# A change to a kernel

A Trainium2 kernel in raw Bass. Each change is traced through the code before it is run; then its result is given, and at the end why.

## The inputs

From the reference program:

~~~python
D_MODEL = 1024
BATCH = 1
SEQ = 512
DEPTH = 2
CTX_LEN = 256
GRID_W = 64
HEAD_DIM = 64
N_HEADS = D_MODEL // HEAD_DIM
CONV_CH = D_MODEL // 2
FOURIER_CH = D_MODEL // 2
FOURIER_GROUP = 64
CONV_WIDTH = 3
WIN_ROWS = 8
WIN_COLS = 16
D_FF = 4 * D_MODEL
N_MOD = 6
EPS = 1e-6
N_META = 16
BLOCK = 128
META_PAD = BLOCK - N_META
ROPE_THETA = 10000.0
NORM_EPS = 1e-6
NEG_INF = -1e30
SWA_HEADS = D_MODEL // (2 * HEAD_DIM)
SWA_KV_HEADS = SWA_HEADS // 4
SWA_GROUP = SWA_HEADS // SWA_KV_HEADS
SWA_WINDOW = 128
SWA_WIDTH = SWA_HEADS * HEAD_DIM
SWA_KV_WIDTH = SWA_KV_HEADS * HEAD_DIM
CONV_CHANNELS = D_MODEL // 2
CONV_WIDTH_2 = 31
CONV_LN_EPS = 1e-5
SB_HEADS = D_MODEL // HEAD_DIM
SB_WIDTH = SB_HEADS * HEAD_DIM
AB_SPLITS = (SWA_WIDTH, SWA_KV_WIDTH, SWA_KV_WIDTH, SWA_WIDTH, 2 * CONV_CHANNELS, CONV_CHANNELS)
AB_IN = sum(AB_SPLITS)
AB_MIX = SWA_WIDTH + CONV_CHANNELS
SB_SPLITS = (SB_WIDTH, SB_WIDTH, SB_WIDTH, SB_WIDTH)
SB_IN = sum(SB_SPLITS)
def setup_inputs(seed=0):
    out = dict(first_inputs(seed))
    for name, value in second_inputs(seed + 1).items():
        if name != "x":
            out[name + "_2"] = value
    return out
def setup_inputs(seed=0):
    import zlib
    import numpy as np
    out = dict(_drawn_inputs(seed))
    spreads = {}
    factors = {'norm_mix_g': 3.977,
     'norm_mlp_g': 17.908,
     'na_q_g': 200.0,
     'na_k_g': 200.0,
     'na_rpb': 200.0,
     'ab_sinks_2': 200.0,
     'ab_conv_ln_b_2': 200.0,
     'meta_tokens_2': 5.068,
     'ab_pre_norm_2': 40.083,
     'ab_conv_b_2': 64.0,
     'ab_conv_ln_g_2': 64.0,
     'ab_post_norm_2': 64.0,
     'sb_pre_norm_2': 56.862,
     'sb_post_norm_2': 64.0,
     'ctx': 6.788,
     'c_ctx': 6.223,
     'na_w_qkv': 5.338,
     'na_w_out': 5.375}
    for name, (base, spread) in spreads.items():
        noise = np.random.default_rng([zlib.crc32(name.encode()), seed]).standard_normal(out[name].shape)
        drawn = base * np.exp(spread * noise) if base else spread * noise
        out[name] = __import__('jax').numpy.asarray(drawn.astype(out[name].dtype))
    for name, factor in factors.items():
        out[name] = (out[name] * factor).astype(out[name].dtype)
    return out
~~~

## The kernel

This version passes the check below. Parts that the changes do not touch are left out, as marked.

~~~python
from contextlib import ExitStack
import numpy as np
import concourse.bass as bass
from concourse import mybir
F32 = mybir.dt.float32
F32R = mybir.dt.float32r
ALU = mybir.AluOpType
ACT = mybir.ActivationFunctionType
AX_X = mybir.AxisListType.X
P = 128
D = 1024
KT_D = D // P
NX = 512
NC = 256
NM = 16
N1 = NX + NC
N2 = NX + NM
HD = 64
HEADS = D // HD
GRID_W, GRID_R = 64, NX // 64
# ... lines 21 to 24 left out
TAPS = 31
# ... lines 26 to 29 left out
TW = 1024
SW = 776
RPB_R, RPB_C = 15, 31
RPB_PAD = 32
# ... lines 34 to 39 stand in the diff
    if layer == 1:
        return []
    tiles = [(q, kk) for q in ada_quads(c) for kk in range(4)]
    first = i if c else i - 1
    return tiles[2 * first:2 * first + 2] if first >= 0 else []
ADA_TURN = 1
def ada_after_in1(i):
    tiles = [(4 + q, kk) for q in range(8) for kk in range(4)]
    if i < 2:
        return tiles[0:4 * i]
# ... lines 50 to 57 stand in the diff
            t(("ada", 0, 4 * q + kk))
    for i in range(6):
        t(("dft", i))
# ... lines 61 to 70 left out
    for layer in range(2):
# ... lines 72 to 101 left out
        t(("out4", m))
# ... lines 103 to 108 stand in the diff
def _groups():
    g = GROUPS.append
# ... lines 111 to 122 stand in the diff
        if i == 8:
            g(("adat", 0, 1))
# ... lines 125 to 192 left out
GROUP = {key: i for i, key in enumerate(GROUPS)}
# ... lines 194 to 197 left out
NH = (NX + NM) // 2
VEC = {}
def _vec():
    at = 0
# ... lines 202 to 204 left out
        VEC[name] = (at, n)
        at += n
    return at
NVEC = _vec()
CON = {}
# ... lines 210 to 216 stand in the diff
NCON = _con()
NA_BASE = [0, 8, 24, 32]
NA_KIND = [0, 1, 1, 2]
NA_WIDE = [16, 8, 0]
NA_VT = [(0, 1), (6, 7), (7, 8), (2, 3)]
def build(nc, stream, xT, ctxT, metaT, vecs, consts, d64, ropes, rpb, out):
    with ExitStack() as ctx:
        def sb(name, shape, dt=F32, scope=ctx):
            return scope.enter_context(nc.sbuf_tensor(name, shape, dt))
        def sem(name):
            return ctx.enter_context(nc.semaphore(name))
        def sems(name, n):
            return [sem(f"{name}{i}") for i in range(n)]
        XT = sb("XT", [P, KT_D, N1])
        raw = sb("raw", [P, 4, TW])
        WH = sb("WH", [P, 4, TW], F32R)
        WL = sb("WL", [P, 4, TW], F32R)
        S = sb("S", [P, 4 * SW])
# ... lines 235 to 245 stand in the diff
        def v(name, j=None, n=1):
            at, width = VEC[name]
            return vec[:, at:at + width] if j is None else vec[:, at + j:at + j + n]
        def c_(name):
            at, width = CON[name]
# ... lines 251 to 264 stand in the diff
            OH2 = sb("OH2", [P, KT_D, NX], F32R, s)
            KT1 = sb("KT1", [P, KT_D, N1], F32, s)
# ... lines 267 to 313 left out
        def pair(g):
            q, kind = g % 4, GROUPS[g][0]
            flat = ps[:, 2 * q:2 * q + 2, :].rearrange("p b n -> p (b n)")
            half2 = kind in ("in3", "rot", "lnsum", "pw", "out3", "k4")
            return flat[:, 512 - N2 // 2:512 + N2 // 2] if half2 else flat
        def ada_rows(layer, s):
            return (ada_rows0[:, s, :], FT[:, s, 0:512])[layer]
# ... lines 321 to 337 left out
        half = TAPS // 2 + 1
# ... lines 339 to 348 left out
        SB_LOWER = range(TILE["q4", 1] + 3, TILE["g4", KT_D - 1] + 4)
# ... lines 350 to 365 left out
        def sem(name):
            return ctx.enter_context(nc.semaphore(name))
        def sems(name, n):
            return [sem(f"{name}{i}") for i in range(n)]
        raw_loaded = sems("raw_loaded", 4)
# ... lines 371 to 386 stand in the diff
        rstd_done = sem("rstd_done")
# ... lines 388 to 451 left out
        ones_set = sem("ones_set")
# ... lines 453 to 458 stand in the diff
        NORM_MOD = [(0, 0), (0, 3), (1, 0), (1, 3), None, None]
        X_GROUP = [None, lambda j: GROUP["out1", j], lambda j: GROUP["down", 0, CHUNKS - 1, j],
                   lambda j: GROUP["out2", j], lambda j: GROUP["down", 1, CHUNKS - 1, j], None]
# ... lines 462 to 465 left out
        ROOT, RSTD = small[:, 16:22], small[:, 24:30]
# ... lines 467 to 475 left out
        def mod_col(layer, sec, j, e):
            at = 2 * (KT_D * sec + j) + e
            return mod[layer][:, at:at + 1]
        MLP_N = [N1, NX]
        MLP_H = [(HH1, HL1), (HH3, HL3)]
        MLP_T = [2 * 14, 2 * 8]
        MLP_G = [2 * 14, 2 * 12]
# ... lines 483 to 497 left out
        def last_group(n):
# ... lines 499 to 501 left out
            if kind == "down":
# ... lines 503 to 510 stand in the diff
                return GROUP["qk1", i + 8 * (kind == "k1")]
            return GROUP[TILES[n]]
        block = ctx.enter_context(nc.Block())
# ... lines 514 to 526 stand in the diff
                    sp.wait_ge(bias_done, 3 * (h - 1))
                for r in range(8):
                    at = RPB_PAD + h * RPB_R * RPB_C + r * RPB_C - 16
# ... lines 530 to 536 stand in the diff
            for w in range(4):
                for t in range(6):
                    g = GROUP["v1", w, t]
                    sp.wait_ge(ps_free[g % 4], turn(g) + 1)
            for t in range(3):
                sp.dma_start(V1s[0:64, t, :], V1[64:128, t, :]).then_inc(v_shift, 16)
                sp.dma_start(V1s[64:128, t, :], V1[0:64, t + 1, :]).then_inc(v_shift, 16)
            for h in range(2, HEADS):
# ... lines 545 to 551 stand in the diff
                    sp.wait_ge(x_done_odd, m // 2 + 1)
                else:
                    sp.wait_ge(x_done, KT_D + m // 2 + 1)
                sp.dma_start(out[m * P:(m + 1) * P, :], XT[:, m, 0:NX]).then_inc(stored, 16)
# ... lines 556 to 566 stand in the diff
                    pool.wait_ge(post_t, KT_D * layer + m + 1)
                    nc.gpsimd.tensor_tensor(XT[:, m, 0:n], XT[:, m, 0:n], y[:, m, 0:n], ALU.add).then_inc(x_done, 1)
            def mask_bias(h, kinds):
# ... lines 570 to 573 left out
                for a in kinds:
                    at = 16 - NA_WIDE[a]
                    nc.gpsimd.tensor_tensor(NA_MASKED[h % 2][:, :, a, :], NA_BIAS[h % 2][:, :, at:at + 32],
                                            mask[:, a:a + 1, :].broadcast_to([P, 8, 32]), ALU.add).then_inc(bias_done, 1)
            def rotate(i):
                g = GROUP["rot", i]
                pool.wait_ge(ps_full[g % 4], turn(g) + 1)
                t, dst = (S0, S1)[i % 2][:, 0:N2], KR[:, 0, :] if i == 0 else QR[:, i - 1, :]
                pool.wait_ge(rope_in, 16)
                nc.gpsimd.tensor_tensor(t, t, rope[:, 0, :], ALU.mult).then_inc(rope_cos, 1)
# ... lines 584 to 595 stand in the diff
                    mask_bias(k // 4 + 1, [k % 4])
                pool.wait_ge(r_done, k + 1)
# ... lines 598 to 616 stand in the diff
                pool.wait_ge(r_done, NS + k + 1)
# ... lines 618 to 650 stand in the diff
                nc.scalar.activation(WH[:, slot, :], raw[:, slot, :], ACT.Copy).then_inc(hi_done[slot], 1)
            def ahead(n, q=None, st=0, sg=0):
                if n + AHEAD < NT:
                    upper(n + AHEAD, q, st, sg)
            def full(g, q=None, sg=0):
                act.wait_ge(ps_full[g % 4], turn(g, q, sg) + 1)
            def free(g, q=None, sg=0):
# ... lines 658 to 670 stand in the diff
                    ins = nc.scalar.activation(ROOT[0:rows, a:b], pair(g)[0:rows, a:b], ACT.Sqrt, bias=c_("eps")[0:rows])
                ins.then_inc(ps_free[g % 4], 1)
            def square(r, j):
                n = NORM_N[r]
                wait_x(act, r, j)
                if j >= 3:
# ... lines 677 to 688 stand in the diff
                    t = (S0, S1)[j % 2]
                    if NORM_MOD[r] is None:
                        nc.scalar.activation(hh[:, j, 0:n], t[:, 0:n], ACT.Copy).then_inc(h_hi, 1)
                        continue
                    layer, sec = NORM_MOD[r]
                    if n > NX:
                        nc.scalar.activation(hh[:, j, NX:n], t[:, NX:n], ACT.Identity, bias=mod_col(layer, sec, j, 1))
                    o, i = hh[:, j, 0:NX], t[:, 0:NX]
# ... lines 697 to 703 stand in the diff
                if i < 4:
                    full(g)
                    nc.scalar.activation(FT[:, i, :], pair(g)[:, 0:N1], ACT.Copy).then_inc(ps_free[g % 4], 1)
                elif i % 3 == 1:
# ... lines 708 to 713 left out
                    nc.scalar.activation(S0[:, 0:N1], pair(g)[:, 0:N1], ACT.Copy).then_inc(ps_free[g % 4], 1)
# ... lines 715 to 989 left out
            def sb_side(j):
# ... lines 991 to 1002 left out
                else:
                    at = NH * (kind == "k1")
# ... lines 1005 to 1027 left out
        def _(dve):
            def full(g, q=None, sg=0):
# ... lines 1030 to 1050 stand in the diff
                full(g, q, MLP_G[0])
# ... lines 1052 to 1068 stand in the diff
                if j >= 2:
                    dve.wait_ge(sq_used, 7 * r + j - 1)
                nc.vector.tensor_tensor(S2[:, 0:n], S2[:, 0:n], (S0, S1)[j % 2][:, 0:n], ALU.add).then_inc(sq_used, 1)
# ... lines 1072 to 1076 left out
            def norm(r):
                n = NORM_N[r]
                hh, hl = NORM_H[r]
                if r:
# ... lines 1081 to 1093 stand in the diff
                    if NORM_MOD[r] is None:
                        nc.vector.tensor_tensor(hl[:, j, 0:n], t[:, 0:n], hh[:, j, 0:n].bitcast(F32), ALU.subtract)\
                          .then_inc(h_ready, 1)
                        return
                    if n > NX:
                        nc.vector.scalar_tensor_tensor(hl[:, j, NX:n], t[:, NX:n], mod_col(layer, sec, j, 1),
                                                       hh[:, j, NX:n].bitcast(F32), ALU.add, ALU.subtract)
                    o, i, h = hl[:, j, 0:NX], t[:, 0:NX], hh[:, j, 0:NX]
                    if r == 2:
                        o, i, h = na_order(o), grid(i), na_order(h)
                    nc.vector.scalar_tensor_tensor(o, i, mod_col(layer, sec, j, 0), h.bitcast(F32), ALU.add,
                                                   ALU.subtract).then_inc(h_ready, 1)
# ... lines 1106 to 1111 stand in the diff
                        nc.vector.scalar_tensor_tensor(t[:, 0:n], XT[:, j, 0:n], v(NORM_G[r], j), pair(g)[:, 0:n],
                                                       ALU.mult, ALU.mult).then_inc(tn_done, 1)
                    else:
                        if n > NX:
                            nc.vector.scalar_tensor_tensor(t[:, NX:n], XT[:, j, NX:n], amul[:, 2 * j + 1:2 * j + 2],
# ... lines 1117 to 1123 stand in the diff
                nc.vector.sem_inc(ps_free[g % 4], 1)
            def x_update(g, m, layer, sec, n, q=None, sg=0, order=False):
                full(g, q, sg)
# ... lines 1127 to 1134 left out
            def mixer_out(kind, layer, r, n, order=False):
                for m in range(KT_D):
                    x_update(GROUP[kind, m], m, layer, 2, n, order=order)
# ... lines 1138 to 1151 stand in the diff
            for i in range(16):
                g = GROUP["in1", i]
                j = (i - 4) // 3
                if i >= 4 and i % 3 == 2:
# ... lines 1156 to 1163 left out
                    nc.vector.sem_inc(ps_free[g % 4], 1)
# ... lines 1165 to 1378 left out
                nc.vector.tensor_tensor(s, s, c_("swamask")[0:q, 0:w], ALU.add).then_inc(s_biased, 1)
# ... lines 1380 to 1459 left out
                nc.vector.tensor_tensor(s, s, c_("sbmask"), ALU.add).then_inc(s_biased, 1)
# ... lines 1461 to 1481 left out
            def sb_side(j):
# ... lines 1483 to 1492 left out
                else:
                    at = NH * (kind == "k1")
# ... lines 1495 to 1498 left out
            def sb_lower(j):
# ... lines 1500 to 1502 left out
                elif kind != "k1" and m + 1 < KT_D:
                    n = TILE["q4" if kind == "q" else "k4", m + 1] + 3
                else:
                    return
                slot = n % 4
                dve.wait_ge(hi_done[slot], n // 4 + 1 - ADA_FIRST // 4)
                nc.vector.tensor_tensor(WL[:, slot, :], raw[:, slot, :], WH[:, slot, :].bitcast(F32), ALU.subtract)\
                  .then_inc(lo_done[slot], 1)
            for j in range(NB // 2 + 3):
                if j < NB // 2:
# ... lines 1513 to 1525 left out
            post(1)
# ... lines 1527 to 1533 stand in the diff
            def parts(slot, h):
                return ((WH[:, slot, :], h[0]), (WH[:, slot, :], h[1]), (WL[:, slot, :], h[0]))
# ... lines 1536 to 1539 left out
            def project(g, tile, h, n, depth=KT_D, width=P, col=0, ready=None, q=None, st=0, sg=0):
                weights(tile, q, st)
                empty(g, q, sg)
                for k in range(depth):
                    if ready is not None:
                        ready(k)
                    for i, (w, x) in enumerate(parts(tile % 4, h)):
                        lhs = w[:, k * width + col:k * width + col + P]
                        first, last = k == 0 and i == 0, k == depth - 1 and i == 2
# ... lines 1549 to 1559 stand in the diff
                            for w in ws:
                                for cols in column_parts(n):
                                    ins = nc.tensor.matmul(pair(g)[:, cols], w[:, tile % 4, k * P:(k + 1) * P], x[:, k, cols],
                                                           start=(k == 0 and x is h[0] and w is WH),
                                                           stop=(k == KT_D - 1 and x is h[1]))
                            if k == KT_D - 1 and x is h[1]:
                                ins.then_inc(ps_full[g % 4], 1)
            def plain(g, lhs, rhs, n):
                empty(g)
# ... lines 1569 to 1610 stand in the diff
                    empty(g, q, MLP_G[0])
# ... lines 1612 to 1623 stand in the diff
# ... lines 1624 to 1627 left out
                for t in range((n + P - 1) // P):
                    g = GROUP[kind, w, t]
                    at = min(t * P, n - P)
                    empty(g)
                    for k in range(KT_D):
                        for i, (x, rhs) in enumerate(((h[0], WH), (h[0], WL), (h[1], WH))):
                            nc_last = k == KT_D - 1 and i == 2
                            ins = nc.tensor.matmul(pair(g)[:, 0:256], x[:, k, at:at + P],
# ... lines 1636 to 1660 stand in the diff
            for t in range(6):
# ... lines 1662 to 1666 left out
                ins.then_inc(ps_full[g % 4], 1)
# ... lines 1668 to 1677 left out
                tile = TILE["dft", i]
# ... lines 1679 to 1692 left out
            def mixed(k):
                if k < 4:
                    pe.wait_ge(mix_ready, k + 1)
                else:
                    g = GROUP["dft2", k - 4]
                    pe.wait_ge(ps_free[g % 4], turn(g) + 1)
# ... lines 1699 to 1701 left out
            def mlp_up(layer, c, q):
                r = 1 + 2 * layer
                for i in range(4):
                    if c == 0 and i < 2:
                        if i == 0:
                            project_two([(GROUP["up", layer, 0, j], TILE["up", layer, 0, j], MLP_N[layer]) for j in range(2)],
                                        MLP_H[layer], r)
                    else:
# ... lines 1710 to 1716 stand in the diff
                    pe.wait_ge(hid_ready, count if q is None else count + 8 * q)
# ... lines 1718 to 1825 left out
                        ins = nc.tensor.transpose(pair(g)[0:w, t * P:(t + 1) * P], S1[:, t * P:t * P + w], c_("ident"))
# ... lines 1827 to 1861 left out
                    nc.tensor.transpose(bank[:, i * P:(i + 1) * P], p[:, i * P:(i + 1) * P], c_("ident"))
                nc.tensor.transpose(bank[0:NM, w:w + q], p[0:q, w:w + NM], c_("ident")[0:q, 0:q]).then_inc(pt_full, 1)
# ... lines 1864 to 1949 left out
                    nc.tensor.transpose(ps[:, 4 + e, i * P:(i + 1) * P], a[:, i * P:(i + 1) * P], c_("ident"))
                nc.tensor.transpose(sb_meta(k), a[:, w + NM - P:w + NM], c_("ident")).then_inc(pt_full, 1)
# ... lines 1952 to 1979 left out
def shape_constants():
    f = np.float32
# ... lines 1982 to 1988 stand in the diff
# ... lines 1989 to 1993 left out
    for kind, t in ((0, 0), (1, 1), (2, 3)):
# ... lines 1995 to 2004 left out
    d64 = np.concatenate([np.kron(np.eye(2), np.cos(a)), np.kron(np.eye(2), np.sin(a))], 1) * HD ** -0.5
    half = HD // 2
# ... lines 2007 to 2010 left out
    dft = np.zeros((6, P, TW))
    for n, tiles, first in ((NX, 4, 0), (NC, 2, 4)):
        t = n - 1 - np.arange(n)
        a = 2 * np.pi * (np.outer(t, t) % n) / n
        both = np.concatenate([np.cos(a), -np.sin(a)], 1) * n ** -0.5
# ... lines 2016 to 2021 left out
    consts, d64, ropes, dft = shape_constants()
# ... lines 2023 to 2027 left out
        kind, i = key[0], key[-1]
# ... lines 2029 to 2039 left out
        if kind in ("q1", "k1", "v1"):
# ... lines 2041 to 2045 left out
        if kind in ("q4", "k4", "v4", "g4"):
# ... lines 2047 to 2051 left out
        return np.repeat(col(x), 2, axis=1)
# ... lines 2053 to 2063 left out
        "sinks": np.tile(a["ab_sinks_2"][0][None, :], (P, 1)),
    }
    arrays = {
        "stream": np.stack([tile(key) for key in TILES]),
# ... lines 2068 to 2080 left out
~~~

## The check

Each version is built for the chip and then run in the instruction-level simulator with its race detector on. The run must end, and the outputs must be finite and agree with the reference within bounds. A version can fail by a data race, a semaphore race, a deadlock, NaN or inf, wrong values, a read of memory that it has not written, or a refusal by the build. The simulator fills memory that was never written with NaN and refuses most reads of bytes that still belong to an earlier tile. The race detector takes semaphore waits and drains, with what follows from them, as order. Queue order serves between TensorE's matmuls and transposes, except in the row-tile case below; on another engine it does not order a compute instruction's write after an earlier compute instruction's read, whatever the distance. It also counts as data races, when nothing orders them, two engines on one PSUM bank and 32-partition quadrant, reads included; two matmuls from different row tiles of one tiling mode into one bank and quadrant; and two Pool instructions in which different Q7 cores both read or both write the same 16 partitions, the cores being counted from each operand's start partition. A wait on an engine's compute instruction covers its earlier compute instructions. Most reads of SBUF or PSUM bytes last written under another tensor's name are refused, padding included.

## Change 1, to the kernel above

~~~diff
--- before.py
+++ after.py
@@ -34,6 +34,7 @@
 WIDE = 48
 TILES = []
 ADA_FIRST = 16
+FIRST_QUADS = (0, 2, 1, 3)
 def ada_quads(c):
     return [3 * (c // 2)] if c % 2 == 0 else [3 * (c // 2) + 1, 3 * (c // 2) + 2]
 def ada_after_up(layer, c, i):
@@ -50,8 +51,9 @@
     return tiles[2 * i:2 * i + 2]
 def _order():
     t = TILES.append
-    for m in range(ADA_FIRST):
-        t(("ada", 0, m))
+    for q in FIRST_QUADS:
+        for kk in range(4):
+            t(("ada", 0, 4 * q + kk))
     for i in range(16):
         t(("in1", i))
         for q, kk in ada_after_in1(i):
@@ -103,6 +105,10 @@
 _order()
 TILE = {key: i for i, key in enumerate(TILES)}
 NT = len(TILES)
+def is_ada(n):
+    return TILES[n][0] == "ada"
+def rounded(n):
+    return sum(m % 4 == n % 4 and not is_ada(m) for m in range(n + 1))
 IN1_COLS = [12, 13, 14, 15] + [x for j in range(4) for x in (j, 4 + j, 8 + j)]
 IN3_COLS = [x for j in range(4) for x in (14 + j, 10 + j)] + [4, 0, 1, 2, 3, 5, 6, 7, 8, 9, 18, 19, 20, 21]
 GROUPS = []
@@ -111,12 +117,12 @@
     def norm(r):
         g(("normc", r))
         g(("norm", r))
-    for q in range(4):
-        g(("adaq", 0, q))
+    g(("adaf", 0))
     norm(0)
-    g(("adat", 0, 0))
     for i in range(16):
         g(("in1", i))
+        if i == 1:
+            g(("adaf", 1))
         for q, kk in ada_after_in1(i):
             if kk == 0:
                 g(("adaq", 0, q))
@@ -210,7 +216,7 @@
 def _con():
     at = 0
     for name, n in (("ident", P), ("mean", P), ("lnmean", P), ("headmean", P), ("rot", P), ("namask", 96),
-                    ("swamask", 2 * P), ("sbmask", P), ("eps", 1), ("lneps", 1), ("meta", 1)):
+                    ("swamask", 2 * P), ("sbmask", P), ("eps", 1), ("lneps", 1), ("meta", 1), ("sel", 2)):
         CON[name] = (at, n)
         at += n
     return at
@@ -235,11 +241,8 @@
         vec = sb("vec", [P, NVEC])
         con = sb("con", [P, NCON])
         mod = [sb(f"mod{i}", [P, 96]) for i in range(2)]
-        ada_sum = sb("ada_sum", [P, 32])
         amul = sb("amul", [P, 16])
         sig_c = sb("sig_c", [P, 16])
-        cond = sb("cond", [P, 16])
-        cond4 = sb("cond4", [P, KT_D, 4], F32R)
         small = sb("small", [P, 32])
         qg8 = sb("qg8", [P, 1])
         S0, S1, S2, S3 = (S[:, i * SW:(i + 1) * SW] for i in range(4))
@@ -251,14 +254,21 @@
             return con[:, at:at + width]
         with ExitStack() as s:
             HH1 = sb("HH1", [P, KT_D, N1], F32R, s)
+            with ExitStack() as s2:
+                sb("below_first_rows", [P, 4, N1], F32, s2)
+                first_rows = sb("first_rows", [P, 4, 512], F32, s2)
             HL1 = sb("HL1", [P, KT_D, N1], F32R, s)
+            with ExitStack() as s2:
+                ADA0 = sb("ADA0", [P, ADA_FIRST, TW], F32, s2)
             GH1 = sb("GH1", [P, KT_D, N1], F32R, s)
             with ExitStack() as s2:
                 sb("below_rows", [P, 4, N1], F32, s2)
                 ada_rows0 = sb("ada_rows0", [P, 4, 512], F32, s2)
             GL1 = sb("GL1", [P, KT_D, N1], F32R, s)
             FT = sb("FT", [P, 4, N1], F32, s)
+            sb("beside_ada", [P, ADA_FIRST * TW - 2 * KT_D * N1 - 4 * N1], F32, s)
             D64 = sb("D64", [P, 2 * P], F32, s)
+            cond = sb("cond", [P, KT_D, 32], F32, s)
         with ExitStack() as s:
             with ExitStack() as s2:
                 QT1 = sb("QT1", [P, KT_D, NX], F32, s2)
@@ -371,16 +381,17 @@
         hi_done = sems("hi_done", 4)
         lo_done = sems("lo_done", 4)
         dft_used = sem("dft_used")
-        ada_added = sem("ada_added")
-        ada_used = sem("ada_used")
+        ada_in = sems("ada_in", 4)
+        ada_rowed = sem("ada_rowed")
+        ada_copied = sem("ada_copied")
         ps_full = sems("ps_full", 4)
         ps_free = sems("ps_free", 4)
         const_in = sem("const_in")
+        d64_in = sem("d64_in")
         x_in = sem("x_in")
         cond_sig = sem("cond_sig")
+        cond_zero = sem("cond_zero")
         cond_mul = sem("cond_mul")
-        cond_hi = sem("cond_hi")
-        cond_lo = sem("cond_lo")
         amul_done = sem("amul_done")
         sq_done = sem("sq_done")
         sq_used = sem("sq_used")
@@ -453,6 +464,8 @@
         stored = sem("stored")
         def turn(index, q=None, step=0):
             return index // 4 if q is None else index // 4 + (step // 4) * q
+        def tile_turn(n, q=None, step=0):
+            return turn(n - ADA_FIRST, q, step)
         NORM_N = [N1, N1, N1, NX, N2, N2]
         NORM_H = [(HH1, HL1), (HH1, HL1), (HH2, HL2), (HH3, HL3), (HH4, HL4), (HH5, HL5)]
         NORM_G = ["gmix0", "gmlp0", "gmix1", "gmlp1", "pre3", "pre4"]
@@ -503,8 +516,6 @@
                 return GROUP[TILES[n][:3] + (2 * i + 1,)]
             if kind == "pw":
                 return GROUP["pw", 2 * i + 1]
-            if kind == "ada":
-                return GROUP["adaq", TILES[n][1], i // 4]
             if kind == "dft":
                 return GROUP["dft2", 3]
             if kind in ("q1", "k1"):
@@ -514,13 +525,22 @@
         @block.sync
         def _(sp):
             rows = stream.rearrange("t p n -> (t p) n")
-            for slot in range(4):
-                sp.dma_start(raw[:, slot, :], stream[slot]).then_inc(raw_loaded[slot], 16)
+            def load_first(slot):
+                sp.dma_start(raw[:, slot, :], stream[ADA_FIRST + slot]).then_inc(raw_loaded[slot], 16)
+            def load_ada(i):
+                sp.dma_start(ADA0[:, 4 * i:4 * i + 4, :], stream[4 * i:4 * i + 4].rearrange("t p n -> p t n"))\
+                  .then_inc(ada_in[i], 16)
+            load_first(0)
+            load_first(1)
+            for i in range(4):
+                load_ada(i)
+            load_first(2)
+            load_first(3)
             def load_tiles(first, last):
-                with sp.Fori(first // 4, last // 4) as i:
+                with sp.Fori((first - ADA_FIRST) // 4, (last - ADA_FIRST) // 4) as i:
                     for slot in range(4):
                         sp.wait_ge(lo_done[slot], i)
-                        sp.dma_start(raw[:, slot, :], rows[bass.ds(4 * P * i + P * slot, P), :])\
+                        sp.dma_start(raw[:, slot, :], rows[bass.ds(4 * P * i + P * (ADA_FIRST + slot), P), :])\
                           .then_inc(raw_loaded[slot], 16)
             def load_bias(h):
                 if h >= 2:
@@ -530,7 +550,7 @@
                     src = bass.AP(rpb.tensor, at, [[1, 16], [RPB_C, 8], [1, WIDE]])
                     sp.dma_start(NA_BIAS[h % 2][r:P:8], src).then_inc(bias_in[h % 2], 16)
             before_bias = (TILE["out2", 0] + 3 + 3) // 4 * 4
-            load_tiles(4, before_bias)
+            load_tiles(ADA_FIRST + 4, before_bias)
             sp.wait_ge(qk_done, 16)
             load_bias(0)
             load_bias(1)
@@ -545,7 +565,7 @@
                 load_bias(h)
             load_tiles(before_bias, NT)
             for n in range(NT // 4 * 4, NT):
-                sp.wait_ge(lo_done[n % 4], n // 4)
+                sp.wait_ge(lo_done[n % 4], tile_turn(n))
                 sp.dma_start(raw[:, n % 4, :], stream[n]).then_inc(raw_loaded[n % 4], 16)
             for m in range(KT_D):
                 if m % 2:
@@ -556,11 +576,13 @@
             sp.wait_ge(stored, 16 * KT_D)
         @block.gpsimd
         def _(pool):
-            def split(slot, count):
-                pool.wait_ge(hi_done[slot], count)
+            def split(n):
+                if is_ada(n):
+                    return
+                slot = n % 4
+                pool.wait_ge(hi_done[slot], rounded(n))
                 nc.gpsimd.tensor_tensor(WL[:, slot, :], raw[:, slot, :], WH[:, slot, :].bitcast(F32),
                                         ALU.subtract).then_inc(lo_done[slot], 1)
-            first = ADA_FIRST // 4
             def post_add(layer):
                 n, y = ((N2, Y3), (NX, Y5))[layer]
                 for m in range(0, KT_D, 1 + layer):
@@ -584,12 +606,11 @@
                 pool.wait_ge(ps_free[g % 4], turn(g) + 1)
                 pool.wait_ge(rope_cos, i + 1)
                 nc.gpsimd.tensor_tensor(dst, dst, t, ALU.add).then_inc(rope_done, 1)
-            def split_tiles(i0, i1):
-                with pool.Fori(i0, i1) as i:
-                    for slot in range(4):
-                        split(slot, i + 1 - first)
-            attention = (TILE["out2", 0] + 3) // 4
-            split_tiles(first, attention)
+            def split_tiles(first, last):
+                for n in range(first, last):
+                    split(n)
+            attention = (TILE["out2", 0] + 3) // 4 * 4
+            split_tiles(ADA_FIRST, attention)
             mask_bias(0, range(3))
             for k in range(NS):
                 if k % 4 < 3 and k // 4 + 1 < HEADS:
@@ -598,19 +619,13 @@
                 p = NA_P[k % 3]
                 r = small[:, 10 + k % 2:11 + k % 2]
                 nc.gpsimd.tensor_tensor(p, p, r.broadcast_to([P, 512]), ALU.mult).then_inc(p_norm, 1)
-            sinks = (TILE["out3", 0] + 3) // 4
-            rotation = TILE["in3", 12] // 4
-            split_tiles(attention, rotation)
-            n = 4 * rotation
+            sinks = (TILE["out3", 0] + 3) // 4 * 4
+            n = attention
             for i in range(5):
-                while n <= TILE["in3", 12 + i]:
-                    split(n % 4, n // 4 + 1 - first)
-                    n += 1
+                split_tiles(n, TILE["in3", 12 + i] + 1)
+                n = TILE["in3", 12 + i] + 1
                 rotate(i)
-            while n % 4:
-                split(n % 4, n // 4 + 1 - first)
-                n += 1
-            split_tiles(n // 4, sinks)
+            split_tiles(n, sinks)
             for k in range(SS):
                 b, h = SWA_STEPS[k]
                 q, n = P if b < 4 else NM, SWA_FULL[b] * P + NM
@@ -618,33 +633,27 @@
                 p = SWA_P[k % 3][0:q, 0:n]
                 r = small[0:q, 10 + k % 2:11 + k % 2]
                 nc.gpsimd.tensor_tensor(p, p, r.broadcast_to([q, n]), ALU.mult).then_inc(p_norm, 1)
-            between = (TILE["out3", KT_D - 1] + 4) // 4
+            between = (TILE["out3", KT_D - 1] + 4) // 4 * 4
             split_tiles(sinks, between)
             post_add(0)
-            split_tiles(between, SB_LOWER[0] // 4)
-            for n in range(SB_LOWER[0] // 4 * 4, SB_LOWER[0]):
-                split(n % 4, n // 4 + 1 - first)
-            for n in range(SB_LOWER[-1] + 1, NT):
-                split(n % 4, n // 4 + 1 - first)
+            split_tiles(between, SB_LOWER[0])
+            split_tiles(SB_LOWER[-1] + 1, NT)
             post_add(1)
         @block.scalar
         def _(act):
             AHEAD = 3
             def upper(n, q=None, st=0, sg=0):
+                if is_ada(n):
+                    return
                 slot = n % 4
-                act.wait_ge(raw_loaded[slot], 16 * turn(n, q, st) + 16)
-                if n >= 4:
-                    kind, layer, i = TILES[n - 4][0], TILES[n - 4][1], TILES[n - 4][-1]
-                    if n - 4 < ADA_FIRST:
-                        pass
-                    elif kind == "dft" and i < 5:
+                act.wait_ge(raw_loaded[slot], 16 * tile_turn(n, q, st) + 16)
+                if not is_ada(n - 4):
+                    kind, i = TILES[n - 4][0], TILES[n - 4][-1]
+                    if kind == "dft" and i < 5:
                         act.wait_ge(dft_used, i + 1)
                     elif kind == "g4" or kind in ("q4", "k4") and i:
                         last = ("g", i) if kind == "g4" else ("q" if kind == "q4" else "k1", i - 1)
                         act.wait_ge(side_full, SIDE_AT[last] + 1)
-                    elif kind == "ada" and i % 4 < 3:
-                        count = 3 * (i // 4 - 4 if layer == 0 else i // 4 + 8) + i % 4 + 1
-                        act.wait_ge(ada_used, count if q is None else count + 9 * q)
                     else:
                         g = last_group(n - 4)
                         act.wait_ge(ps_full[g % 4], turn(g, q, sg) + 1)
@@ -658,13 +667,14 @@
                 act.wait_ge(ps_free[g % 4], turn(g, q, sg) + 1)
             act.dma_start(vec[:], vecs).then_inc(const_in, 16)
             act.dma_start(con[:], consts).then_inc(const_in, 16)
-            act.dma_start(D64[:], d64).then_inc(const_in, 16)
             act.dma_start(XT[:, :, 0:NX], xT.rearrange("(j p) n -> p j n", p=P)).then_inc(x_in, 16)
             act.dma_start(XT[:, :, NX:N1], ctxT.rearrange("(j p) n -> p j n", p=P)).then_inc(x_in, 16)
-            act.wait_ge(const_in, 48)
+            act.dma_start(D64[:], d64).then_inc(d64_in, 16)
+            act.wait_ge(const_in, 32)
             nc.scalar.activation(sig_c[:], v("cond"), ACT.Sigmoid).then_inc(cond_sig, 1)
-            act.wait_ge(cond_mul, 1)
-            nc.scalar.activation(cond4[:, :, 0:2], cond[:].rearrange("p (k c) -> p k c", c=2), ACT.Copy).then_inc(cond_hi, 1)
+            nc.scalar.activation(ROOT[:, 0:1], c_("eps"), ACT.Sqrt)
+            upper(ADA_FIRST)
+            upper(ADA_FIRST + 1)
             def root(g, n):
                 full(g)
                 for rows, a, b in token_parts(n):
@@ -677,12 +687,11 @@
                     act.wait_ge(sq_used, 7 * r + j - 2)
                 dst = (S0, S1)[j % 2] if j else S2
                 nc.scalar.activation(dst[:, 0:n], XT[:, j, 0:n], ACT.Square).then_inc(sq_done, 1)
-            def norm(r, squared=0, after_squares=lambda: None):
+            def norm(r, squared=0):
                 n = NORM_N[r]
                 hh = NORM_H[r][0]
                 for j in range(squared, KT_D):
                     square(r, j)
-                after_squares()
                 root(GROUP["normc", r], n)
                 for j in range(KT_D):
                     act.wait_ge(tn_done, KT_D * r + j + 1)
@@ -697,7 +706,8 @@
                     if r == 2:
                         o, i = na_order(o), grid(i)
                     nc.scalar.activation(o, i, ACT.Identity, bias=mod_col(layer, sec, j, 0)).then_inc(h_hi, 1)
-            norm(0, after_squares=lambda: [upper(n) for n in range(ADA_FIRST, ADA_FIRST + AHEAD)])
+            norm(0)
+            upper(ADA_FIRST + 2)
             for i in range(16):
                 ahead(TILE["in1", i])
                 g = GROUP["in1", i]
@@ -1030,21 +1040,18 @@
                 dve.wait_ge(ps_full[g % 4], turn(g, q, sg) + 1)
             def free(g, q=None, sg=0):
                 dve.wait_ge(ps_free[g % 4], turn(g, q, sg) + 1)
+            nc.vector.memset(cond[:], 0.0).then_inc(cond_zero, 1)
             dve.wait_ge(cond_sig, 1)
-            nc.vector.tensor_tensor(cond[:], sig_c[:], v("cond"), ALU.mult).then_inc(cond_mul, 1)
-            dve.wait_ge(cond_hi, 1)
-            nc.vector.tensor_tensor(cond4[:, :, 2:4], cond[:].rearrange("p (k c) -> p k c", c=2),
-                                    cond4[:, :, 0:2].bitcast(F32), ALU.subtract).then_inc(cond_lo, 1)
+            two = [x.rearrange("p (k c) -> p k c", c=2) for x in (sig_c[:], v("cond"))]
+            dve.wait_ge(cond_zero, 1)
+            nc.vector.tensor_tensor(cond[:, :, 0:2], two[0], two[1], ALU.mult).then_inc(cond_mul, 1)
             nc.vector.tensor_scalar(qg8[:], v("qg"), HD ** -0.5, None, ALU.mult).then_inc(qg_done, 1)
             def ada_quad(layer, quad, q=None):
                 g = GROUP["adaq", layer, quad]
-                first = layer == 0 and quad < 4
-                r = 2 if first else 4
                 full(g, q, MLP_G[0])
-                nc.vector.tensor_scalar(ada_rows(layer, quad % (4 - layer))[0:r], pair(g)[0:r, 0:512], 1.0, None, ALU.mult)\
+                nc.vector.tensor_scalar(ada_rows(layer, quad % (4 - layer)), pair(g)[:, 0:512], 1.0, None, ALU.mult)\
                   .then_inc(ps_free[g % 4], 1)
-                if first:
-                    nc.vector.sem_inc(lo_done[3], 1)
+                nc.vector.sem_inc(lo_done[TILE["ada", layer, 4 * quad + 3] % 4], 1)
             def ada_cols(layer, batch, q=None):
                 g = GROUP["adat", layer, batch]
                 w = 8 * (4 - layer)
@@ -1052,17 +1059,24 @@
                 cols = slice(w * batch, w * batch + w) if q is None else bass.ds(w * batch + w * q, w)
                 at, width = VEC[f"adab{layer}"]
                 bias, to = vec[:, at:at + width][:, cols], mod[layer][:, cols]
-                if layer == 0 and batch == 0:
-                    nc.vector.tensor_tensor(to, pair(g)[:, 0:w], bias, ALU.add).then_inc(ps_free[g % 4], 1)
-                    return
-                both = pair(g)[:, 0:2 * w].rearrange("p (n a e) -> p n a e", a=2, e=2)
-                first = ada_sum[:, 0:w].rearrange("p (n e) -> p n e", e=2)
-                nc.vector.tensor_tensor(first, both[:, :, 0, :], bias.rearrange("p (n e) -> p n e", e=2), ALU.add)\
-                  .then_inc(ada_added, 1)
-                count = batch + 2 * layer + layer
-                dve.wait_ge(ada_added, count if q is None else count + q)
-                nc.vector.tensor_tensor(to.rearrange("p (n e) -> p n e", e=2), first, both[:, :, 1, :], ALU.add)\
+                nc.vector.tensor_tensor(to, pair(g)[:, 0:w], bias, ALU.add).then_inc(ps_free[g % 4], 1)
+            def first_rows_out(i):
+                g = GROUP["adaf", i]
+                dve.wait_ge(ada_rowed, i + 1)
+                nc.vector.tensor_scalar(first_rows[:, 2 * i:2 * i + 2, :].rearrange("p q n -> p (q n)"), pair(g), 1.0, None,
+                                        ALU.mult).then_inc(ada_copied, 1)
+            def first_cols(i):
+                g = GROUP["adaf", i]
+                full(g)
+                at = VEC["adab0"][0]
+                to, bias = (x.rearrange("p (h s c) -> p h s c", h=2, s=2)[:, :, i, :] for x in (mod[0][:, 0:32], vec[:, at:at + 32]))
+                nc.vector.tensor_tensor(to, pair(g)[:, 0:16].rearrange("p (h c) -> p h c", h=2), bias, ALU.add)\
                   .then_inc(ps_free[g % 4], 1)
+                free(g)
+                half = slice(8 * i, 8 * i + 8)
+                nc.vector.scalar_tensor_tensor(amul[:, half], mod[0][:, 16:32][:, half], 1.0, v("gmix0")[:, half],
+                                               ALU.add, ALU.mult).then_inc(amul_done, 1)
+                dve.wait_ge(amul_done, i + 1)
             def norm_sum(r, j):
                 n = NORM_N[r]
                 dve.wait_ge(sq_done, KT_D * r + j + 1)
@@ -1081,13 +1095,16 @@
                     rstd(GROUP["normc", r], n, rstd_done)
                 if NORM_MOD[r] is not None:
                     layer, sec = NORM_MOD[r]
-                    free(GROUP["adat", layer, {0: 0, 1: 2, 2: 3, 3: 3}[r]])
+                if r == 0:
+                    first_cols(0)
+                elif NORM_MOD[r] is not None:
+                    free(GROUP["adat", layer, {1: 2, 2: 3, 3: 3}[r]])
                     nc.vector.scalar_tensor_tensor(amul[:], mod[layer][:, 16 * (sec + 1):16 * (sec + 2)], 1.0,
                                                    v(NORM_G[r]), ALU.add, ALU.mult).then_inc(amul_done, 1)
                 g = GROUP["norm", r]
                 full(g)
-                if NORM_MOD[r] is not None:
-                    dve.wait_ge(amul_done, r + 1)
+                if r and NORM_MOD[r] is not None:
+                    dve.wait_ge(amul_done, r + 2)
                 def lower(j):
                     dve.wait_ge(h_hi, KT_D * r + j + 1)
                     t = (S0, S1)[j % 2]
@@ -1106,6 +1123,10 @@
                 for j in range(KT_D):
                     wait_x(dve, r, j)
                     t = (S0, S1)[j % 2]
+                    if r == 0 and j == 4:
+                        lower(3)
+                        first_rows_out(1)
+                        first_cols(1)
                     if j >= 2:
                         dve.wait_ge(h_ready, KT_D * r + j - 1)
                     if NORM_MOD[r] is None:
@@ -1117,7 +1138,7 @@
                                                            pair(g)[:, NX:n], ALU.mult, ALU.mult)
                         nc.vector.scalar_tensor_tensor(t[:, 0:NX], XT[:, j, 0:NX], amul[:, 2 * j:2 * j + 1],
                                                        pair(g)[:, 0:NX], ALU.mult, ALU.mult).then_inc(tn_done, 1)
-                    if j:
+                    if j and (r, j) != (0, 4):
                         lower(j - 1)
                 lower(KT_D - 1)
                 dve.wait_ge(h_ready, KT_D * r + KT_D)
@@ -1138,14 +1159,10 @@
                     if m >= 2:
                         norm_sum(r, m - 1)
                 norm_sum(r, KT_D - 1)
-            ada_quad(0, 0)
-            ada_quad(0, 1)
             for j in range(1, KT_D):
                 norm_sum(0, j)
-            ada_quad(0, 2)
-            ada_quad(0, 3)
+            first_rows_out(0)
             rstd(GROUP["normc", 0], N1, rstd_done)
-            ada_cols(0, 0)
             norm(0)
             for at in (0, NX + 1, N1 + 2):
                 nc.vector.memset(S1[:, at:at + 1], 0.0).then_inc(zpad_set, 1)
@@ -1527,7 +1544,7 @@
         @block.tensor
         def _(pe):
             def weights(n, q=None, st=0):
-                pe.wait_ge(lo_done[n % 4], turn(n, q, st) + 1)
+                pe.wait_ge(lo_done[n % 4], tile_turn(n, q, st) + 1)
             def empty(g, q=None, sg=0):
                 if g >= 4:
                     pe.wait_ge(ps_free[g % 4], turn(g, q, sg))
@@ -1549,11 +1566,13 @@
                         for cols in column_parts(n):
                             ins = nc.tensor.matmul(pair(g)[:, cols], lhs, x[:, k, cols], start=first, stop=last)
                 ins.then_inc(ps_full[g % 4], 1)
-            def project_two(items, h, r):
+            def project_two(items, h, r, halfway=lambda: None):
                 for g, tile, n in items:
                     weights(tile)
                     empty(g)
                 for k in range(KT_D):
+                    if k == KT_D // 2:
+                        halfway()
                     for x, written, ws in ((h[0], h_hi, (WH, WL)), (h[1], h_ready, (WH,))):
                         pe.wait_ge(written, KT_D * r + k + 1)
                         for g, tile, n in items:
@@ -1569,42 +1588,58 @@
                 for cols in column_parts(n):
                     ins = nc.tensor.matmul(pair(g)[:, cols], lhs, rhs[:, cols], start=True, stop=True)
                 ins.then_inc(ps_full[g % 4], 1)
-            def token_rstd(gc, g, n, rstd_ready, count):
+            def token_rstd(gc, g, n, rstd_ready, count, between=lambda: None):
                 empty(gc)
                 for t, w in token_tiles(n):
                     ins = nc.tensor.matmul(pair(gc)[0:w, t:t + 1], S2[:, t * P:t * P + w], c_("mean")[:, 0:1],
                                            start=True, stop=True)
                 ins.then_inc(ps_full[gc % 4], 1)
+                between()
                 empty(g)
                 pe.wait_ge(rstd_ready, count)
                 for t, w in token_tiles(n):
                     ins = nc.tensor.matmul(pair(g)[:, t * P:t * P + w], RSTD[0:w, t:t + 1].broadcast_to([w, P]),
                                            c_("ident")[0:w, 0:w], start=True, stop=True)
                 ins.then_inc(ps_full[g % 4], 1)
-            def norm(r):
+            def norm(r, between=lambda: None):
                 pe.wait_ge(sq_used, 7 * r + 7)
-                token_rstd(GROUP["normc", r], GROUP["norm", r], NORM_N[r], rstd_done, r + 1)
-            def ada_first(quad):
-                g = GROUP["adaq", 0, quad]
+                token_rstd(GROUP["normc", r], GROUP["norm", r], NORM_N[r], rstd_done, r + 1, between)
+            def ada_blocks(o, tiles, half):
+                for k in range(4 * half, 4 * half + 4):
+                    ins = nc.tensor.matmul(o[32 * (k % 4):32 * (k % 4) + 32], cond[:, k, :], tiles[k // 2 - 2 * half][:, 512 * (k % 2):512 * (k % 2) + 512],
+                                           start=(half == 0), stop=(half == 1))
+                    yield k, ins
+            def ada_first(i):
+                g = GROUP["adaf", i]
                 empty(g)
-                for slot in range(4):
-                    pe.wait_ge(raw_loaded[slot], 16 * (quad + 1))
-                    for kb in range(2):
-                        k = 2 * slot + kb
-                        ins = nc.tensor.matmul(pair(g)[0:2, 0:512], cond[:, 2 * k:2 * k + 2],
-                                               raw[:, slot, 512 * kb:512 * kb + 512], start=(k == 0), stop=(k == KT_D - 1))
-                    ins.then_inc(lo_done[slot] if slot < 3 else ps_full[g % 4], 1)
-            def ada_tile(layer, quad, kk, q=None):
-                g, tile = GROUP["adaq", layer, quad], TILE["ada", layer, 4 * quad + kk]
-                if kk == 0:
+                for n in range(2):
+                    pe.wait_ge(ada_in[2 * i + n], 16)
+                    for half in range(2):
+                        at = 4 * (2 * i + n) + 2 * half
+                        for k, ins in ada_blocks(pair(g)[:, 512 * n:512 * n + 512], (ADA0[:, at, :], ADA0[:, at + 1, :]), half):
+                            pass
+                ins.then_inc(ada_rowed, 1)
+            def first_turn(i):
+                g = GROUP["adaf", i]
+                pe.wait_ge(ada_copied, i + 1)
+                for n in range(2):
+                    for x in range(4):
+                        at = 2 * (4 * n + x)
+                        ins = nc.tensor.matmul(pair(g)[:, at:at + 2], first_rows[:, 2 * i + n, x * P:(x + 1) * P], c_("sel"),
+                                               start=True, stop=True)
+                ins.then_inc(ps_full[g % 4], 1)
+            def ada_pair(layer, quad, half, q=None):
+                g, tile = GROUP["adaq", layer, quad], TILE["ada", layer, 4 * quad + 2 * half]
+                if half == 0:
                     empty(g, q, MLP_G[0])
-                weights(tile, q, MLP_T[0])
-                for kb in range(2):
-                    for i, w in enumerate((WH, WL)):
-                        ins = nc.tensor.matmul(pair(g)[0:4, 0:512], cond4[:, 2 * kk + kb, :],
-                                               w[:, tile % 4, 512 * kb:512 * kb + 512],
-                                               start=(kk == 0 and kb == 0 and i == 0), stop=(kk == 3 and kb == 1 and i == 1))
-                ins.then_inc(ada_used if kk < 3 else ps_full[g % 4], 1)
+                for n in (tile, tile + 1):
+                    pe.wait_ge(raw_loaded[n % 4], 16 * tile_turn(n, q, MLP_T[0]) + 16)
+                tiles = [raw[:, n % 4, :] for n in (tile, tile + 1)]
+                for k, ins in ada_blocks(pair(g)[:, 0:512], tiles, half):
+                    if k == KT_D - 1:
+                        ins.then_inc(ps_full[g % 4], 1)
+                    elif k % 2:
+                        ins.then_inc(lo_done[(tile + k // 2 - 2 * half) % 4], 1)
             def ada_rows_in(layer, batch, q=None):
                 g, last = GROUP["adat", layer, batch], GROUP["adaq", layer, (4 - layer) * (batch + 1) - 1]
                 if g - last != 4:
@@ -1612,12 +1647,11 @@
                 pe.wait_ge(ps_free[last % 4], turn(last, q, MLP_G[0]) + 1)
             def ada_turn(layer, batch):
                 g = GROUP["adat", layer, batch]
-                r = 2 if layer == 0 and batch == 0 else 4
                 for n in range(4 - layer):
                     for x in range(4):
-                        at = r * (4 * n + x)
-                        ins = nc.tensor.transpose(pair(g)[:, at:at + r], ada_rows(layer, n)[0:r, x * P:(x + 1) * P],
-                                                  c_("ident")[0:r, 0:r])
+                        at = 2 * (4 * n + x)
+                        ins = nc.tensor.matmul(pair(g)[:, at:at + 2], ada_rows(layer, n)[:, x * P:(x + 1) * P], c_("sel"),
+                                               start=True, stop=True)
                 ins.then_inc(ps_full[g % 4], 1)
             def values(kind, h, w, n):
                 t0 = TILE[kind, 2 * w]
@@ -1636,25 +1670,26 @@
                                                    rhs[:, s0:s0 + 2, k * P:(k + 1) * P],
                                                    start=(k == 0 and i == 0), stop=nc_last)
                     ins.then_inc(ps_full[g % 4], 1)
-            pe.wait_ge(const_in, 48)
+            pe.wait_ge(const_in, 32)
             pe.wait_ge(cond_mul, 1)
-            for quad in range(4):
-                ada_first(quad)
-            norm(0)
-            ada_rows_in(0, 0)
-            ada_turn(0, 0)
-            pe.wait_ge(cond_lo, 1)
+            ada_first(0)
+            norm(0, between=lambda: first_turn(0))
             H1 = (HH1, HL1)
+            def second_half():
+                ada_first(1)
+                first_turn(1)
             for i in range(16):
                 if i == 0:
-                    project_two([(GROUP["in1", j], TILE["in1", j], N1) for j in range(2)], H1, 0)
+                    project_two([(GROUP["in1", j], TILE["in1", j], N1) for j in range(2)], H1, 0, second_half)
                 elif i > 1:
                     project(GROUP["in1", i], TILE["in1", i], H1, N1)
                 for quad, kk in ada_after_in1(i):
-                    ada_tile(0, quad, kk)
+                    if kk % 2:
+                        ada_pair(0, quad, kk // 2)
                 if i == 8:
                     ada_rows_in(0, 1)
                     ada_turn(0, 1)
+            pe.wait_ge(d64_in, 16)
             for i in range(4):
                 g = GROUP["in1", i]
                 pe.wait_ge(ps_free[g % 4], turn(g) + 1)
@@ -1710,7 +1745,8 @@
                         project(GROUP["up", layer, c, i], TILE["up", layer, c, i], MLP_H[layer], MLP_N[layer],
                                 q=q, st=MLP_T[layer], sg=MLP_G[layer])
                     for quad, kk in ada_after_up(layer, c, i):
-                        ada_tile(1, quad, kk, q)
+                        if kk % 2:
+                            ada_pair(1, quad, kk // 2, q)
             def mlp_down(layer, c, q):
                 def hidden(k):
                     count = 4 * (CHUNKS * layer + c) + k + 1
@@ -1982,7 +2018,8 @@
     con = {"ident": np.eye(P), "mean": np.full((P, P), 1.0 / D), "lnmean": np.full((P, P), 1.0 / HALF),
            "headmean": np.kron(np.eye(2), np.full((HD, HD), 1.0 / HD)),
            "eps": np.full((P, 1), EPS), "lneps": np.full((P, 1), LN_EPS),
-           "meta": (np.arange(P)[:, None] >= P - NM).astype(float)}
+           "meta": (np.arange(P)[:, None] >= P - NM).astype(float),
+           "sel": (np.arange(P)[:, None] % 32 == np.arange(2)[None, :]).astype(float)}
     rot = np.zeros((P, P))
     for d in range(P):
         if d % HD < HD // 2:
~~~

### Trace

1. The diff, in order.
- Tiles and groups: `FIRST_QUADS` reorders the first 16 tiles; `is_ada` and `rounded` are new; groups `adaq` 0..3 and `adat` 0,0 become `adaf` 0 and 1; con gains `sel`.
- SBUF: `first_rows` inside HL1's range, `ADA0` over GH1/GL1/FT, `cond` [P,8,32] in the scope; `cond4` and `ada_sum` go.
- Semaphores: `ada_in`, `ada_rowed`, `ada_copied`, `d64_in`, `cond_zero` arrive; `tile_turn` shifts counts by ADA_FIRST.
- SP: loads 16 ada tiles into ADA0 and starts raw at tile 16.
- Pool: `split(n)` skips ada tiles and waits `rounded(n)`.
- ACT: `upper` returns for ada tiles; D64 gets its own semaphore.
- DVE: `first_rows_out`, `first_cols`, amul in halves, `ada_quad` increments `lo_done` for every quad.
- PE: `ada_blocks` in four column blocks, `ada_first`, `first_turn`, `ada_pair`, a halfway hook in `project_two`.

2. Offsets, in floats from HH1. HH1 is 0..6143, HL1 6144..12287, ADA0 12288..28671. GH1, GL1 and FT end at 27648, and `beside_ada` has 16384-12288-3072 = 1024, ending at 28672, so D64 and cond lie above ADA0. first_rows is 9216..11263, which is HL1 j=4..6.
Can HL1 be written while first_rows is needed? At j == 4 DVE runs `lower(3)`, `first_rows_out(1)`, `first_cols(1)`; the last waits `full(g)`, signalled by `first_turn(1)`, the last reader. `lower(4)` follows. Closed. FT is written after ps_full of in1 0, whose last matmuls follow `ada_first(1)` on PE, so ADA0's reads are over.

3. Space: the printed permanent tensors sum to 6144+12288+3104+1125+192+32+32+1 = 22918 floats plus vec; with 29184 that is 52102 plus vec, or 208408 bytes plus vec. The Trainium skill's SBUF page gives about 208 KiB usable, leaving about 1,100 floats for vec beside this scope; the left-out scopes are not counted. The vec names are partly left out; the printed ones are 192 for adab and 8 to 16 for most others. No excess is shown.

4. Values. PE writes `o[32 * (k % 4):...]` with start for k 0..3 and stop for 4..7. Each quadrant of a bank holds its own group: its start clears only that quadrant's bits, as the Trainium skill's PSUM page states, so k and k+4 accumulate. cond columns 2..31 are zeroed; `sel` sums rows with p%32 = 0 or 1 over the four blocks. adaf i, n holds quad i+2n (order 0,2,1,3); `first_cols` writes h*16+8i, the same quads. amul half i uses mod 16+8i. Correct.

5. Group order: adaf0=0, normc=1, norm=2, in1 0=3, in1 1=4, adaf1=5. in1 1 waits ps_free[0]>=1, given by `first_cols(0)`; adaf1 waits ps_free[1]>=1, given by ACT's root. Does the halfway hook block? PE reaches it after h_ready 4; DVE's `lower(3)` gives that before `first_rows_out(1)` waits ada_rowed 2. No cycle. amul_done reaches 2 in r=0 and 3 in r=1, matching `r + 2`.

6. raw slots. SP's row is 4i+16+slot: i=1 gives tile 20 and waits lo_done[0]>=1, given for tile 16 by Pool. Tiles 18..21 are quad 4: PE increments lo_done for 18 (k=1), 19 (k=3), 20 (k=5), and DVE for 21 after full. Each slot's increments chain through SP's load and raw_loaded, so no two compete for one count. Is WH overwritten early when `upper(25)` skips the n-4 wait? Tile 25's load needs the release of tile 21, which PE reaches after tile 17's matmuls. That closes it.

7. hi_done. `upper` now begins `if is_ada(n): return`, so `hi_done[slot]` gets no increment for an ada tile. Pool was moved to `rounded(n)`. Are there other waiters? DVE's `sb_lower` has
`dve.wait_ge(hi_done[slot], n // 4 + 1 - ADA_FIRST // 4)`,
which no hunk alters; the hunk offsets either side are both +17 (1138 block to 1527 block), so nothing changes between. That expression counts every tile of the slot from 16 on, ada included.

8. The deficit, by hand. Layer 0: quad 4 takes tiles 18..21, one per slot; the fourteen pairs 23,24; 26,27; ... 62,63 add 7, 6, 7, 8 to slots 0..3. So 8, 7, 8, 9. Layer 1: one pair of chunks is 28 tiles, with ada at offsets 2,3,5,6 in the even chunk and 13,14,16,17,19,20,22,23 in the odd one (the downs between them), three per slot. Four such periods, for 12 quads, give 12 per slot. Deficit: 19 to 21 per slot.

9. Can later increments make it up? `SB_LOWER` starts at `TILE["q4", 1] + 3`. From there only the remaining q4, k4, g4 and out4 tiles follow, at most about 40, or ten per slot, fewer than 19. Even if ACT rounded every tile to the end, the first such wait would be unmet. ACT cannot do so anyway, since its `upper` waits on raw_loaded behind lo_done.

10. Consequence: DVE stops in `sb_lower`, the increment `.then_inc(lo_done[slot], 1)` never comes, and PE's `weights(n)` waits `lo_done[n % 4] >= tile_turn + 1` for that tile; SP's next load waits on the same semaphore. Pool's splits exclude the SB_LOWER range, so no other engine supplies the increment. The left-out lines 1500 to 1502 only choose n.

11. Weighing: the new aliasing, column blocks and slot hand-over close by their waits. The stale count in `sb_lower` is certain on every schedule and reached in the last layer. The forecast is that the run stalls there with DVE, PE and SP waiting for ever.

Verdict before the run: it deadlocks (chance of passing: 3 in 100).

### Result

The version deadlocked.

~~~text
DeadlockException: Deadlock detected!
simulate(): machine quiescent with 61 timeline(s) still parked — deadlock:
  core 0 I-1199: parked on SemWait { wait: SyncWait { sync_type: semaphore, id: 105, ant_name: Some("hi_done1"), wait_mode: sem_ge_imm, wait_value: Some(69), wait_reg: None }, receive_overhead_ns: 35 }
  core 0 I-17394: parked on SemWait { wait: SyncWait { sync_type: semaphore, id: 158, ant_name: Some("side_free"), wait_mode: sem_ge_imm, wait_value: Some(1), wait_reg: None }, receive_overhead_ns: 29 }
[cut]
~~~

## Trying a fix

Step 7 found it: the wait on `hi_done1` for 69 is `sb_lower`'s formula at tile 289, whereas by step 8's deficit of 19 ACT supplies only 50. The `side_free` line belongs to another timeline; the rest is cut. The wait needs `rounded(n)`, as in Pool's `split`.

~~~diff
--- before.py
+++ after.py
@@ -1523,5 +1523,5 @@
                     return
                 slot = n % 4
-                dve.wait_ge(hi_done[slot], n // 4 + 1 - ADA_FIRST // 4)
+                dve.wait_ge(hi_done[slot], rounded(n))
                 nc.vector.tensor_tensor(WL[:, slot, :], raw[:, slot, :], WH[:, slot, :].bitcast(F32), ALU.subtract)\
                   .then_inc(lo_done[slot], 1)
~~~

`rounded(n)` counts exactly the tiles of the slot that ACT copies up to n, so the wait ends with tile n's copy and still orders DVE's read of `WH` after it. `lo_done` keeps one increment per tile, ada included, so its counts stay as they are. No space changes. The remaining risk is a race, or another old count in a left-out line of the last layer, which the stall hid; the earlier layers already ran past their waits. Chance of passing: 86 in 100.

The patched version passed the check.

The pass confirms that the patch cures the fault and keeps the change; it was not run on a chip. It does not confirm "`sb_lower`'s formula at tile 289" or "only 50": the first only solves the old formula for 69, and a fuller count, which rests partly on left-out lines, puts tile 289 before `SB_LOWER`, where `sb_lower` does not wait; the second rests on step 8's deficit of 19, which is not supported. "`lo_done` keeps one increment per tile, ada included" is false for the first 16 tiles, which give none.

## Why change 1 failed

The try named the right line but read the parked wait wrongly. By a tile count that rests partly on left-out lines, `q4` starts near tile 318, and the first tile that Pool splits after `SB_LOWER` is 353. `rounded(353)` is 353 // 4 + 1 - 4 - 16 = 69, where 16 is that slot's count of ada tiles from tile 16 on. I-1199 is therefore more likely Pool's wait in `split`, held up behind the stall in `sb_lower`. The patched version changes `sb_lower` alone and passes, which places the fault there.

The rule, that a wait for at least a count needs increments that add up to the count it names, comes from the code and the message. Before the change ACT rounded the ada tiles from tile 16 on as well, so the old formula was exact. A chip would hang too: the Trainium skill's page on hangs lists unsatisfiable semaphore waits as a cause.

The trace in hindsight. The trace's forecast was right; step 7 decided it. Step 8 is false at "three per slot": its own offsets 2,3,5,6 fall on slots 2,3,1,2, and the odd chunk's eight give two each, so a period gives 2,3,4,3. `first = i if c else i - 1` also shifts later even chunks to offsets 1,2,4,5 in the same layout. So "12 per slot" and "19 to 21 per slot" are not supported; layer 0's 8,7,8,9 is right. Layer 1's 48 tiles would spread as 11,15,13,9 in relative slots, their alignment being left out. The deficit is then at least 16, still above the ten of step 9. Layout and step 9's tile count rested on left-out lines. The patched version's pass supports steps 2 to 6.

To carry over. When a change stops some tiles from incrementing a semaphore, list every wait on that semaphore in every engine's block and recount each one's formula, including waits the diff does not touch.
